# A change to a kernel

A Trainium2 kernel in raw Bass. Each change is traced through the code before it is run; then its result is given, and at the end why.

## The inputs

From the reference program:

~~~python
D_MODEL = 1024
BATCH = 1
SEQ = 1024
DEPTH = 1
CHUNK = 64
D_MLSTM = D_MODEL // 2
D_POOL = D_MODEL - D_MLSTM
N_HEADS = 4
HEAD_DIM = D_MLSTM // N_HEADS
CONV_WIDTH = 4
POOL_WINDOWS = (2, 4, 8, 16)
N_POOL_GROUPS = len(POOL_WINDOWS)
POOL_GROUP_DIM = D_POOL // N_POOL_GROUPS
N_EXPERT_GROUPS = 4
EXPERTS_PER_GROUP = 8
N_EXPERTS = N_EXPERT_GROUPS * EXPERTS_PER_GROUP
TOP_K = 2
D_EXPERT = D_MODEL // 2
MOE_BLOCK = 128
EPS = 1e-6
COL_U = 0
COL_V = COL_U + D_MLSTM
COL_O = COL_V + D_MLSTM
COL_I = COL_O + D_MLSTM
COL_F = COL_I + N_HEADS
COL_P = COL_F + N_HEADS
IN_COLS = COL_P + D_POOL
N_MIXERS = 3
N_HEADS_2 = 16
HEAD_DIM_2 = D_MODEL // N_HEADS_2
Q_BLOCK = 128
SG_CHUNK = 128
SG_WIDTH = D_MODEL
SG_GROUPS = 8
SG_GROUP_DIM = SG_WIDTH // SG_GROUPS
CONV_WIDTH_2 = 31
D_FF = 4 * D_MODEL
N_A = (DEPTH + 2) // N_MIXERS
N_B = (DEPTH + 1) // N_MIXERS
N_C = DEPTH // N_MIXERS
_drawn_inputs = setup_inputs
def setup_inputs(seed=0):
    out = dict(first_inputs(seed))
    for name, value in second_inputs(seed + 1).items():
        if name != "x":
            out[name + "_2"] = value
    return out
def setup_inputs(seed=0):
    import zlib
    import numpy as np
    out = dict(_drawn_inputs(seed))
    spreads = {}
    factors = {'b_igate': 200.0,
     'mlstm_norm_g': 3.845,
     'b_pool': 3.77,
     'b_router_group': 4.393,
     'b_router_expert': 4.141,
     'final_g': 2.733,
     'norm_mix_2': 7.982,
     'fox_q_norm_2': 8.0,
     'fox_k_norm_2': 8.0,
     'norm_mlp_2': 8.0}
    for name, (base, spread) in spreads.items():
        noise = np.random.default_rng([zlib.crc32(name.encode()), seed]).standard_normal(out[name].shape)
        drawn = base * np.exp(spread * noise) if base else spread * noise
        out[name] = jnp.asarray(drawn.astype(out[name].dtype))
    for name, factor in factors.items():
        out[name] = (out[name] * factor).astype(out[name].dtype)
    return out
~~~

## The kernel

This version passes the check below. Parts that the changes do not touch are left out, as marked.

~~~python
from contextlib import ExitStack
import concourse.bass as bass
from concourse import mybir
F32 = mybir.dt.float32
F32R = mybir.dt.float32r
I32 = mybir.dt.int32
U32 = mybir.dt.uint32
BF16 = mybir.dt.bfloat16
ALU = mybir.AluOpType
ACT = mybir.ActivationFunctionType
X = mybir.AxisListType.X
P = 128
S = 1024
D = 1024
TT = S // P
KT = D // P
HALF = 512
EPS = 1e-6
SHIFT_A, SCALE_A, GATE_A, SHIFT_F, SCALE_F, GATE_F = range(6)
# ... lines 20 to 31 left out
MAXB = S * 2 // P + NE
HF = 16
# ... lines 34 to 38 left out
def build(nc, a, out):
    top = ExitStack()
    with top:
        def sbuf(ctx, name, shape, dt=F32):
            return ctx.enter_context(nc.sbuf_tensor(name, shape, dt))
        sems = []
        def phase(f, *more, free=True):
            def sem(name):
                sems.append(nc.alloc_semaphore(name))
                return sems[-1]
            f(nc, a, sbuf, sem, psum, bank, ident, ones, mhalf, mods, *more)
            if free:
                nc.clear_and_free_semaphores(sems)
                nc.all_engine_barrier()
                sems.clear()
        psum = top.enter_context(nc.psum_tensor("psum", [P, 8, HALF], F32))
        bank = [psum[:, i, :] for i in range(8)]
        ident = sbuf(top, "ident", [P, P])
        ones = sbuf(top, "ones", [P, P])
        mhalf = sbuf(top, "minus_half", [P, 1])
        mods = nc.dram_tensor("modulation_rows", [12, D], F32, kind="Internal").ap()
        normed_dram = nc.dram_tensor("normed_rows", [S, D], F32, kind="Internal").ap()
        moe_dram = nc.dram_tensor("expert_rows", [MAXB * P, D], F32, kind="Internal").ap()
        f_dram = nc.dram_tensor("log_forget_sums", [HF, S], F32, kind="Internal").ap()
        heads_dram = nc.dram_tensor("heads_outputs", [D, S], F32, kind="Internal").ap()
        rows_dram = (nc.dram_tensor("decay_rows", [TT, HM * P], F32, kind="Internal").ap(),
                     nc.dram_tensor("inter_rows", [TT, HM * P], F32, kind="Internal").ap(),
                     nc.dram_tensor("state_decays", [1, TT * HM], F32, kind="Internal").ap())
        x1_dram = nc.dram_tensor("first_residual", [S, D], F32, kind="Internal").ap()
        x2_dram = nc.dram_tensor("second_residual", [S, D], F32, kind="Internal").ap()
        x3_dram = nc.dram_tensor("third_residual", [S, D], F32, kind="Internal").ap()
        parts = nc.dram_tensor("hidden_parts", [7, FF // (4 * P), P, 2, HALF], F32, kind="Internal").ap()
        stored = nc.alloc_semaphore("heads_stored")
        gated = nc.alloc_semaphore("w_out_gated")
        arena = (nc.sbuf_base + 31) // 32 * 32
        def place(name, kb, shape, dt=F32):
            return nc.alloc_sbuf_tensor_at(name, shape, dt, offset=arena + kb * 1024)
        grow = place("fox_gate_row", 34, [P, D])
        o_ahead = [place(f"fox_out_o_{k}", kb, [P, D]) for k, kb in enumerate((70, 78, 38, 46, 54, 62, 86))]
        w_ahead = [place(f"fox_w_out_{k}", kb, [P, D]) for k, kb in enumerate((74, 82, 42, 50, 58, 66))]
        with ExitStack() as xs:
# ... lines 80 to 93 stand in the diff
    w_in_pk = w_in.rearrange("(p k) n -> p k n", k=KT)
    DM = HM * P
    decay_dram, inter_dram, aprev_dram = rows_dram
    gl8, gm8, em8, oh, mem, io = chosen
    with ExitStack() as ctx:
# ... lines 99 to 138 left out
        xr = sgo
# ... lines 140 to 151 left out
        s_ma, s_ms, s_me, s_mw = [sem("m_" + n) for n in ("acc", "sums", "row", "stored")]
        s_x = [sem(f"y_x{n}") for n in range(4)]
        s_sq, s_e, s_rs, s_sc, s_h, s_tr, s_hh, s_hl = [sem("y_" + n) for n in
            ("square", "eps", "rstd", "scaled", "h", "turned", "h_high", "h_low")]
        idm = sem("y_ident")
        wq, wk = xr[:, 0, 0:DM].rearrange("p (h e) -> p h e", e=P), xr[:, 0, DM:2 * DM].rearrange("p (h e) -> p h e", e=P)
        wqT, wkT = xr[:, 1, 0:DM].rearrange("p (h e) -> p h e", e=P), xr[:, 1, DM:2 * DM].rearrange("p (h e) -> p h e", e=P)
# ... lines 159 to 161 left out
        r_z, r_abs, r_ln, r_ch, r_exp, r_st, r_tr, r_pk = [sem("g_" + n) for n in
            ("mask", "abs", "log", "chain", "exp", "stored", "turned", "columns")]
# ... lines 164 to 175 left out
        grow = wb[:, 1].rearrange("p k t -> p (k t)")
# ... lines 177 to 185 left out
        d_x, d_x1, d_xn = [[sem(f"d_{n}{u}") for u in range(2)] for n in ("x", "x1", "normed")]
# ... lines 187 to 207 left out
        def turned(t):
# ... lines 209 to 215 left out
        with nc.Block() as block:
            @block.sync
            def _(sp):
# ... lines 219 to 222 left out
                def x_tile(t):
# ... lines 224 to 226 left out
                    sp.dma_start(xr[:, t % 4, :], a["x"][0, t * P:(t + 1) * P, :]).then_inc(s_x[t % 4], 16)
# ... lines 228 to 259 left out
                sp.dma_start(spare[:, 3, :], a["norm1_g"].to_broadcast([P, D])).then_inc(s_gr, 16)
# ... lines 261 to 288 left out
                def rows(c):
                    if c >= 1:
                        sp.wait_ge(c_dl, 2 * c - 1)
                    sp.dma_start(negm, decay_dram[c:c + 1, :].to_broadcast([P, DM])).then_inc(d_neg, 16)
                    if c >= 1:
                        if c >= 2:
                            sp.wait_ge(c_qs, c - 1)
                        sp.dma_start(inter, inter_dram[c:c + 1, :].to_broadcast([P, DM])).then_inc(d_int, 16)
# ... lines 297 to 304 left out
                sp.dma_start(aprb[:], aprev_dram.to_broadcast([P, TT * HM])).then_inc(d_apr, 16)
                sp.wait_ge(s_lo, NT - 1)
                sp.dma_start(grow, mods[GATE_A:GATE_A + 1, :].to_broadcast([P, D])).then_inc(d_gate, 16)
# ... lines 308 to 312 left out
                sp.dma_start(shift2, mods[SHIFT_F:SHIFT_F + 1, :].to_broadcast([P, D])).then_inc(d_rows, 16)
# ... lines 314 to 320 left out
                sp.dma_start(scale2, mods[SCALE_F:SCALE_F + 1, :].to_broadcast([P, D])).then_inc(d_rows, 16)
                sp.wait_ge(o_wg, 8)
                sp.dma_start(gain2, a["norm2_g"].to_broadcast([P, D])).then_inc(d_rows, 16)
                sp.wait_ge(o_wl, 8)
                x_again(0)
                for i in range(1, TT + 2):
                    if i >= 2:
                        sp.wait_ge(n_x1, i - 1)
                        sp.dma_start(x1_dram[(i - 2) * P:(i - 1) * P, :], xt[:, i % 2, :]).then_inc(d_x1[i % 2], 16)
                    if 1 <= i < TT - 1:
                        rows(i + 1)
                    if i >= 2:
                        sp.wait_ge(n_xn, i - 1)
                        sp.dma_start(normed_dram[(i - 2) * P:(i - 1) * P, :], xn[:, i % 2, :]).then_inc(d_xn[i % 2], 16)
# ... lines 335 to 341 left out
            def _(pool):
                pool.memset(bt[:], 0.0).then_inc(z, 1)
                pool.memset(zrow[:], 0.0).then_inc(z, 1)
                pool.memset(ones[:], 1.0).then_inc(idm, 1)
                pool.memset(ident[:], 0.0).then_inc(idm, 1)
                pool.memset(mhalf[:], -0.5).then_inc(idm, 1)
# ... lines 348 to 354 left out
                for t in range(TT):
# ... lines 356 to 358 left out
                    pool.tensor_tensor(stat[:, t, 1:2], stat[:, t, 0:1], mhalf[:], ALU.pow).then_inc(s_rs, 1)
# ... lines 360 to 387 left out
                def decay_log(c):
# ... lines 389 to 392 left out
                    pool.tensor_tensor(d, by_head(negm), pk[:, c, 0, :].unsqueeze(2).to_broadcast([P, HM, P]), ALU.add).then_inc(c_dl, 1)
# ... lines 394 to 396 left out
                def skips(c):
# ... lines 398 to 400 left out
                    pool.tensor_tensor(b, u, pcol[:, 24:28].unsqueeze(2).to_broadcast([P, HM, P]), ALU.mult).then_inc(c_bp, 1)
# ... lines 402 to 404 left out
                    pool.tensor_tensor(o, o, pcol[:, 20:24].unsqueeze(2).to_broadcast([P, HM, P]), ALU.mult).then_inc(c_bp, 1)
                def gated_weights(n):
                    pool.wait_ge(d_wo[n], 16)
                    pool.tensor_tensor(wo_raw[n], wo_raw[n], grow, ALU.mult).then_inc(o_wg, 1)
# ... lines 409 to 441 left out
            def _(act):
# ... lines 443 to 456 left out
                def high(n):
# ... lines 458 to 625 left out
            def _(dve):
# ... lines 627 to 649 left out
                def low(n):
# ... lines 651 to 745 left out
                picks = [0]
# ... lines 747 to 770 left out
                for i in range(TT + 3):
                    y, n, lg = i - 1, i - 2, i - 3
                    b = n % 2
                    if 0 <= n < TT:
                        dve.wait_ge(o_mm, n + 1)
                        dve.wait_ge(d_x[b], 16 * (n // 2 + 1))
                        dve.tensor_tensor(xt[:, b, :], xt[:, b, :], psum[:, 5:7, :].rearrange("p b n -> p (b n)"), ALU.add).then_inc(n_x1, 1)
# ... lines 778 to 833 left out
                    if i < TT:
# ... lines 835 to 861 left out
                        dve.tensor_tensor(hn.rearrange("p (b h e) -> p b h e", b=2, h=2), num[:, :, :, 0:P],
                                          pairs(cst[:, 5, :]).unsqueeze(3).to_broadcast([P, 2, 2, P]), ALU.mult).then_inc(c_hn, 1)
# ... lines 864 to 866 left out
            def _(pe):
                def turn(t):
# ... lines 869 to 871 left out
                    if t >= 2:
                        pe.wait_ge(s_hl, t - 1)
                    for k in range(KT):
                        ins = pe.transpose(turned(t)[:, k, :], hrow[:, t % 2, k:D:KT], ident[:])
                    ins.then_inc(s_tr, 1)
# ... lines 877 to 924 left out
                pe.wait_ge(s_hl, 1)
# ... lines 926 to 931 left out
                pe.wait_ge(s_hl, 4)
# ... lines 933 to 940 left out
                pe.wait_ge(s_hl, TT)
# ... lines 942 to 995 left out
                for i in range(TT + 3):
# ... lines 997 to 1023 left out
                    if lg == TT - 1:
                        keep_busy(pe, bank[0], ident, 2)
                    if 0 <= lg < TT:
# ... lines 1027 to 1031 left out
                        pe.matmul(bank[7][:, 0:NG], ones[0:1, :], br[:], start=False, stop=True).then_inc(n_lg, 1)
                        if lg == TT - 1:
                            keep_busy(pe, bank[0], ident, 3)
# ... lines 1035 to 1056 left out
                    if n == 0:
                        keep_busy(pe, bank[7], ident, 2)
                    if n == TT - 1:
                        keep_busy(pe, bank[0], ident, 3)
# ... lines 1061 to 1073 left out
                    if i == 0:
                        pe.wait_ge(p_ev, 2 * HM)
                        keep_busy(pe, bank[7], ident, 6)
                    if i == 1:
                        keep_busy(pe, bank[7], ident, 3)
                    if i < TT:
                        pe.wait_ge(c_hn, i + 1)
# ... lines 1081 to 1087 stand in the diff
        bexp = sbuf(ctx, "block_expert", [1, MAXB], I32)
        npair = sbuf(ctx, "block_pairs", [1, 1], I32)
        WE = KT * DE
# ... lines 1091 to 1097 left out
        with ExitStack() as c2:
# ... lines 1099 to 1104 left out
            gg = sbuf(c2, "gated", [P, DE])
# ... lines 1106 to 1132 left out
            row = sbuf(c2, "slot_row_float", [P, 2, TT])
# ... lines 1134 to 1138 left out
            turned = psum[:, 0:2, :].rearrange("p b n -> p (b n)")
            s_ix, s_tr, s_hh, s_hl = [sem("b_" + n) for n in ("index", "turned", "h_high", "h_low")]
            s_wh, s_wl, s_us = [sem("b_" + n) for n in ("w_high", "w_low", "w_used")]
            s_sg, s_gg, s_gt, s_gh, s_gl, s_ob = [sem("b_" + n) for n in ("silu", "gated", "gatedT", "g_high", "g_low", "out_copied")]
            s_own, s_own2 = sem("b_carrier"), sem("b_carrier2")
            t_cz = sem("t_causal")
            t_gr, t_fg, t_wq = sem("t_row_vectors"), sem("t_row_gain"), sem("t_w_qkv")
            s_last = sem("b_last_stores")
            s_om = sem("b_out_scaled")
            grow = late[:, 0:D]
            w_pk = a["fox_w_in_2"][0].rearrange("(p k) n -> p k n", k=KT)
            s_x = [sem("b_gather0"), sem("b_gather1")]
            s_out = [sem("b_store0"), sem("b_store1")]
            t_c, t_cm, t_rk, t_ch, t_bt, t_be, t_np, t_row, t_oh, t_sl, t_st, t_go, t_ex, t_x1, t_tob = [sem("t_" + n) for n in
                ("consts", "before_mask", "ranks", "chain", "experts_turned", "block_experts", "pairs", "rows", "onehots", "slots", "slots_ready", "gate_in", "exps", "residual", "block_tokens")]
            HW_ = WE // 2
            def over(x, n):
                return x.unsqueeze(len(x.shape)).to_broadcast([*x.shape, n])
# ... lines 1157 to 1182 left out
            with nc.Block() as block:
                @block.sync
                def _(sp):
# ... lines 1186 to 1192 left out
                    sp.wait_ge(t_np, 1)
                    for s, kind in enumerate(("gate", "up")):
# ... lines 1195 to 1202 stand in the diff
                        with sp.If(e_now != e_before):
                            for kind in kinds:
# ... lines 1205 to 1223 left out
                    for g in range(3):
                        sp.dma_start(w_qkv[:, :, g * P:(g + 1) * P], w_pk[:, 0:4, g * D:g * D + P]).then_inc(t_wq, 16)
# ... lines 1226 to 1233 stand in the diff
                    pool.memset(before[:], 1.0).then_inc(t_cm, 1)
                    pool.wait_ge(t_cm, 2)
# ... lines 1236 to 1247 left out
                    for m in range(3):
                        if m == 2:
                            pool.wait_ge(t_np, 1)
                            pool.wait_ge(s_tr, 1)
                        pool.tensor_copy(idx[:, m % 2:m % 2 + 1], slots[:, m:m + 1]).then_inc(s_ix, 1)
                        pool.wait_ge(s_ix, m + 1)
                        pool.indirect_dma_start(xg[:, m % 2, :], None, normed_dram,
                                                bass.IndirectOffsetOnAxis(ap=idx[:, m % 2:m % 2 + 1], axis=0)).then_inc(s_x[m % 2], 16)
                    def gather(n, u, left):
                        if left >= 2:
                            v = 1 - u
                            pool.wait_ge(s_tr, n + 2)
# ... lines 1260 to 1262 left out
                            pool.indirect_dma_start(xg[:, v, :], None, normed_dram,
                                                    bass.IndirectOffsetOnAxis(ap=idx[:, v:v + 1], axis=0)).then_inc(s_x[v], 16)
                    def evacuate(n, u, left):
                        if left >= 1:
                            pool.wait_ge(s_ob, n + 2)
                            pool.tensor_tensor(ob[:, u, :], ob[:, u, :], grow, ALU.mult).then_inc(s_om, 1)
                        if left >= 2:
# ... lines 1270 to 1272 left out
                            pool.dma_start(moe_dram[bass.ds(n * P, P), :], ob[:, u, :]).then_inc(s_out[u], 16)
                    def step(n, u, left):
                        gather(n, u, left)
# ... lines 1276 to 1282 stand in the diff
                    pool.tensor_copy(idb[:], ident[:]).then_inc(t_cz, 1)
                    pool.wait_ge(t_cz, 2)
                    pool.affine_select(out=cf, in_=cf, compare_op=ALU.is_ge, fill=-NEG, base=0,
# ... lines 1286 to 1291 stand in the diff
                    for u in range(2):
                        pool.wait_ge(s_out[u], n_pairs * 16)
# ... lines 1294 to 1297 left out
                def _(pe):
                    pe.sem_inc(s_ob, 1)
                    def turn(u):
                        for k in range(KT):
                            ins = pe.transpose(bank[k // 4][:, (k % 4) * P:(k % 4 + 1) * P], xg[:, u, k:D:KT], ident[:])
                        ins.then_inc(s_tr, 1)
# ... lines 1304 to 1326 left out
                    keep_busy(pe, bank[7], ident, 5)
# ... lines 1328 to 1335 left out
                    keep_busy(pe, bank[7], ident, 5)
                    pe.wait_ge(s_x[0], 16)
                    turn(0)
                    keep_busy(pe, bank[7], ident, 2)
                    pe.wait_ge(s_hl, 1)
                    project(bank[2], 0, 0)
                    keep_busy(pe, bank[7], ident, 4)
# ... lines 1343 to 1348 left out
                    keep_busy(pe, bank[7], ident, 3)
                    def products(n, u, left):
                        if left >= 1:
                            pe.wait_ge(s_hl, n + 2)
# ... lines 1353 to 1358 left out
                        if left == 0:
                            keep_busy(pe, bank[7], ident, 2)
# ... lines 1361 to 1375 left out
                    keep_busy(pe, bank[7], ident, 5)
                @block.scalar
                def _(act):
                    def high_h(m):
                        act.wait_ge(s_tr, m + 1)
                        if not isinstance(m, int) or m >= 1:
                            act.wait_ge(s_hl, m)
                        act.activation(hTh[:].rearrange("p k t -> p (k t)"), turned, ACT.Copy).then_inc(s_hh, 1)
                    act.wait_ge(t_go, 2)
                    act.activation(gex[:], gex[:], ACT.Exp).then_inc(t_ex, 1)
                    act.activation(ed[:], ed[:], ACT.Exp).then_inc(t_ex, 1)
                    split_high(act, "gate", 0, 0, 0)
                    high_h(0)
                    split_high(act, "up", 0, 1, 1)
                    act.wait_ge(s_us, 2)
                    act.activation(sg[:], bank[2], ACT.Silu).then_inc(s_sg, 1)
# ... lines 1392 to 1394 left out
                    def step(n, u, left):
# ... lines 1396 to 1416 left out
                        if left == 0:
                            act.wait_ge(s_om, n)
                            act.sem_inc(s_own2, 1)
                            act.dma_start(moe_dram[bass.ds(n * P - P, P), :], ob[:, 1 - u, :]).then_inc(s_last, 16)
                            act.wait_ge(s_ob, n + 2)
                            act.sem_inc(s_own2, 1)
                            act.dma_start(moe_dram[bass.ds(n * P, P), :], ob[:, u, :]).then_inc(s_last, 16)
# ... lines 1424 to 1426 left out
                def _(dve):
                    def low_h(m):
                        dve.wait_ge(s_hh, m + 1)
                        dve.tensor_tensor(hTl[:].rearrange("p k t -> p (k t)"), turned,
                                          hTh[:].rearrange("p k t -> p (k t)").bitcast(F32), ALU.subtract).then_inc(s_hl, 1)
                    def gated(m, s):
# ... lines 1433 to 1454 left out
                    link(dve.tensor_tensor(rank[:], bank[0][:, 0:TT * NE].rearrange("p (t e) -> p t e", e=NE), starts[:].unsqueeze(1).to_broadcast([P, TT, NE]), ALU.add))
                    dve.wait_ge(t_bt, 2)
                    dve.tensor_copy(bexp[:], bank[2][0:1, 0:MAXB]).then_inc(t_be, 1)
                    link(dve.tensor_tensor(t3[:], oh[:], rank[:].unsqueeze(1).to_broadcast([P, 2, TT, NE]), ALU.mult))
                    link(dve.tensor_reduce(row[:], t3[:], X, ALU.add))
                    link(dve.tensor_scalar(blk[:], row[:], 1.0 / P, 0.5 / P - 0.5, ALU.mult, ALU.add))
                    link(dve.tensor_scalar(blk[:], blk[:], WHOLE, None, ALU.add))
                    link(dve.tensor_scalar(blk[:], blk[:], WHOLE, float(P), ALU.subtract, ALU.mult))
                    dve.tensor_tensor(pos[:], row[:], blk[:], ALU.subtract).then_inc(t_row, 1)
                    dve.tensor_tensor(ohb[:], iblk[:].unsqueeze(1).unsqueeze(1).to_broadcast([P, 2, TT, MAXB]), over(blk[:], MAXB), ALU.is_equal).then_inc(t_oh, 1)
                    dve.wait_ge(t_row, 1)
                    for k in range(2):
                        dve.tensor_tensor(ohp[:, k], ipos[:].unsqueeze(1).to_broadcast([P, TT, P]), over(pos[:, k], P), ALU.is_equal).then_inc(t_oh, 1)
# ... lines 1468 to 1473 left out
                    dve.tensor_copy(rows_i[:], row[:]).then_inc(t_ch, 1)
# ... lines 1475 to 1481 left out
                    link(dve.reciprocal(gate2[:, :, 0], er[:]))
                    link(dve.tensor_tensor(gate2[:, :, 1], gate2[:, :, 0], ed[:], ALU.mult))
# ... lines 1484 to 1486 left out
                    gated(0, 1)
                    low_h(1)
                    split_low(dve, "gate", 2, 0)
                    def step(n, u, left):
# ... lines 1491 to 1498 left out
                        if left >= 1:
                            gated(n + 1, up_at(n + 1))
                        if left >= 2:
                            split_low(dve, "gate", gate_at(n + 2), 1 - u, (0,))
# ... lines 1503 to 1509 stand in the diff
                    over_blocks(dve, step)
def keep_busy(pe, out, ident, n):
    for _ in range(n):
        ins = pe.matmul(out.rearrange("p (j t) -> p j t", t=P), ident[:], ident[:].unsqueeze(1).to_broadcast([P, HALF // P, P]), start=True, stop=True)
    return ins
def split_mm(pe, out, stationary, moving, start, stop):
    (sh, sl), (mh, ml) = stationary, moving
# ... lines 1517 to 1523 stand in the diff
        hTh = sbuf(outer, "fox_hT_high", [P, KT, S], F32R)
        hTl = sbuf(outer, "fox_hT_low", [P, KT, S], F32R)
        with ExitStack() as c2:
# ... lines 1527 to 1546 left out
            F = late[:, 0:2 * S].rearrange("p (h s) -> p h s", h=2)
            pe_ = late[:, 2 * S:2 * S + 11 * P]
            po_ = late[:, 2 * S + 11 * P:2 * S + 26 * P]
            o = late[:, 2 * S + 26 * P:3 * S + 26 * P]
# ... lines 1551 to 1559 left out
            qs.append(sbuf(c2, "q_stacked_odd", [P, 2, S], F32R))
            kh.append(sbuf(c2, "k_high_twice_odd", [P, 2, S], F32R))
            kl.append(sbuf(c2, "k_low_odd", [P, 2, S], F32R))
# ... lines 1563 to 1573 stand in the diff
            s_wf, s_wfh, s_wfl, s_lz, s_ft, s_fx, s_fa, s_fe, s_fl, s_fm, s_fs, s_fst = [sem("v_" + n) for n in
                ("wforget", "high", "low", "logits", "turned", "rows", "abs", "exp", "ln", "log_forget", "sums", "stored")]
            s_la = sem("v_last")
            turned = [psum[:, b:b + 2, :].rearrange("p b (k t) -> p (b k) t", t=P) for b in (0, 2)]
# ... lines 1578 to 1612 left out
            with nc.Block() as block:
                @block.sync
                def _(sp):
# ... lines 1616 to 1621 left out
                    def forget(i, h):
                        if i >= 1:
                            sp.wait_ge(s_add, 16 * (i - 1) + 8 * h + 8)
                        sp.dma_start(F[:, h, :], f_dram[2 * i + h:2 * i + h + 1, :].to_broadcast([P, S])).then_inc(s_f[h], 16)
                    def residual(t):
                        if t >= 3:
                            sp.wait_ge(s_tr, t - 2)
                        sp.dma_start(xr[t % 3], x1_dram[t * P:(t + 1) * P, :]).then_inc(s_x1[t % 3], 16)
                    def forget_half(c):
                        at = slice(c * HALF, (c + 1) * HALF)
                        sp.wait_ge(s_fs, c + 1)
                        sp.dma_start(f_dram[:, at], fr[:, 1, :]).then_inc(s_fst, 16)
# ... lines 1634 to 1636 left out
                        for h in range(2):
                            sp.dma_start(F[:, h, at], f_dram[h:h + 1, at].to_broadcast([P, HALF])).then_inc(s_f[h], 16)
                    def store(t):
                        sp.wait_ge(s_xo, t + 1)
                        sp.dma_start(x2_dram[t * P:(t + 1) * P, :], zr[:, t % 2, :]).then_inc(s_xs[t % 2], 16)
# ... lines 1642 to 1668 left out
                    for i in range(PAIRS):
# ... lines 1670 to 1675 left out
                        if i == PAIRS - 1:
                            sp.wait_ge(s_pj, 2 * NT)
                            sp.dma_start(grow[:], mods[6 + GATE_A:7 + GATE_A, :].to_broadcast([P, D])).then_inc(s_wa, 16)
                            for k in range(6):
                                sp.dma_start(w_ahead[k][:], w_out[k * P:(k + 1) * P, :]).then_inc(s_wa, 16)
                            sp.wait_ge(s_st, 16 * (PAIRS - 1))
                            for k in range(7):
                                sp.dma_start(o_ahead[k][:], o_dram[k * P:(k + 1) * P, :]).then_inc(s_ah, 16)
                        sp.wait_ge(s_o, 8 * i + 8)
                        sp.dma_start(o_dram[i * P:(i + 1) * P, :], o[:]).then_inc(s_st, 16)
                    sp.wait_ge(s_ah, 112)
                @block.gpsimd
                def _(pool):
                    def gather(t):
                        if t >= 2:
                            pool.wait_ge(s_x2, t - 1)
                        for k, r in enumerate((r0, r1)):
                            pool.indirect_dma_start(r[:, t % 2, :], None, moe_dram,
                                                    bass.IndirectOffsetOnAxis(ap=rows_i[:, k, t:t + 1], axis=0)).then_inc(s_g[k][t % 2], 16)
                    def rstd(t):
# ... lines 1696 to 1701 left out
                        pool.tensor_tensor(stat[:, t, 2:4], stat[:, t, 0:2], mhalf[:].to_broadcast([P, 2]), ALU.pow).then_inc(s_rt, 1)
                    def root(m):
# ... lines 1704 to 1708 left out
                        pool.tensor_tensor(ss[:, m % 2, :], ss[:, m % 2, :], mhalf[:].to_broadcast([P, 8]), ALU.pow).then_inc(s_rq, 1)
                    def clear_even():
                        pool.memset(kl[0][:].bitcast(F32), 0.0).then_inc(s_c, 1)
                    def clear_odd():
                        for u in range(2):
                            pool.wait_ge(s_xs[u], 16 * (TT // 2))
                        pool.memset(kl[1][:].bitcast(F32), 0.0).then_inc(s_kz, 1)
# ... lines 1716 to 1743 left out
                        root(n // 2 + 3)
                        root(n // 2 + 4)
# ... lines 1746 to 1756 stand in the diff
                        if c >= 1:
                            pe.wait_ge(s_fx, c)
# ... lines 1759 to 1761 left out
                    def project(q, ks):
# ... lines 1763 to 1767 left out
                        if i == 0:
                            pe.wait_ge(s_hl, t + 1)
# ... lines 1770 to 1779 left out
                    def logits(n, u):
# ... lines 1781 to 1785 left out
                        if j == 0:
                            pe.wait_ge(s_hl, TT)
# ... lines 1788 to 1798 left out
                        pe.matmul(bank[b + c // HALF][:, m - P:m], idb[:], cm[:], start=False, stop=True).then_inc(s_lg, 1)
# ... lines 1800 to 1836 left out
                    def turn_batch(m):
# ... lines 1838 to 1843 left out
                        pe.wait_ge(s_qn, m + 1)
                        for x in range(2):
# ... lines 1846 to 1854 stand in the diff
                    turn_rows(2)
                    keep_busy(pe, bank[7], ident, 1)
                    project(1, range(0, 8))
                    turn_rows(3)
                    keep_busy(pe, bank[7], ident, 2)
# ... lines 1860 to 2014 left out
                def _(act):
# ... lines 2016 to 2040 left out
                    def copy_out(n):
# ... lines 2042 to 2045 left out
                        if g == 0 and h == 0 and i >= 1:
                            act.wait_ge(s_st, 16 * i)
# ... lines 2048 to 2083 left out
                    def out_rows(t):
                        act.wait_ge(s_rt, t + 1)
                        act.wait_ge(s_xn, t + 1)
                        act.activation(zr[:, t % 2, :], zr[:, t % 2, :], ACT.Copy, scale=stat[:, t, 2:3]).then_inc(s_xo, 1)
                    def high_rows(t):
                        act.wait_ge(s_tr, t + 1)
                        act.activation(hTh[:, :, t * P:(t + 1) * P], turned[t % 2], ACT.Copy).then_inc(s_hh, 1)
                    def square_joined(t):
# ... lines 2092 to 2094 left out
                        act.activation(junk[:], xr[t % 3], ACT.Square, scale=D ** -0.5, accum_out=stat[:, t, 0:1]).then_inc(s_sq1, 1)
# ... lines 2096 to 2105 left out
                    def high_forget():
                        act.wait_ge(s_wf, 32)
# ... lines 2108 to 2113 stand in the diff
                    square_joined(1)
                    square_final(1)
# ... lines 2116 to 2287 left out
                def _(dve):
# ... lines 2289 to 2292 left out
                    def forgotten(n, u):
# ... lines 2294 to 2306 left out
                        dve.tensor_tensor_reduce(probs(n, u), psum[:, b:b + 2, :].rearrange("p b n -> p (b n)")[:, 0:width], F[:, h, 0:width],
# ... lines 2308 to 2349 left out
                    def normed(m):
# ... lines 2351 to 2354 left out
                        dve.tensor_tensor(at, at, ss[:, m % 2, :].unsqueeze(2).to_broadcast([P, 8, DH]), ALU.mult).then_inc(s_qn, 1)
                    def low_batch(m):
# ... lines 2357 to 2365 left out
                        if m == 4:
                            dve.wait_ge(s_kz, 1)
# ... lines 2368 to 2373 left out
                    def first_result(t):
# ... lines 2375 to 2377 left out
                        dve.scalar_tensor_tensor(xr[t % 3], r0[:, t % 2, :], gate2[:, t, 0:1], xr[t % 3], ALU.mult, ALU.add).then_inc(s_mg, 1)
                    def second_result(t):
                        dve.wait_ge(s_g[1][t % 2], 16 * (t // 2) + 16)
                        dve.wait_ge(s_mg, t + 1)
                        dve.scalar_tensor_tensor(xr[t % 3], r1[:, t % 2, :], gate2[:, t, 1:2], xr[t % 3], ALU.mult, ALU.add).then_inc(s_x2, 1)
                    def final_scaled(t):
# ... lines 2384 to 2386 left out
                        dve.tensor_tensor(zr[:, t % 2, :], xr[t % 3], final, ALU.mult).then_inc(s_z, 1)
                    def low_rows(t):
                        dve.wait_ge(s_hh, t + 1)
                        dve.tensor_tensor(hTl[:, :, t * P:(t + 1) * P], turned[t % 2], hTh[:, :, t * P:(t + 1) * P].bitcast(F32), ALU.subtract).then_inc(s_hl, 1)
# ... lines 2391 to 2399 stand in the diff
                            dve.wait_ge(s_fst, 16 * c)
                        dve.tensor_scalar(fr[:, 0, :], bank[7][0:HF, :], fb[:], None, ALU.add).then_inc(s_fx, 1)
# ... lines 2402 to 2419 left out
                        dve.wait_ge(s_gain, 64)
                        dve.tensor_scalar(gq[:, 2:3], gq[:, 0:1], -DH ** -0.5, None, ALU.mult).then_inc(s_gn, 1)
# ... lines 2422 to 2427 stand in the diff
                    final_scaled(0)
                    first_result(1)
# ... lines 2430 to 2436 stand in the diff
                    second_result(2)
                    low_weights(1)
                    low_forget()
                    final_scaled(2)
# ... lines 2441 to 2453 stand in the diff
                    final_scaled(4)
                    first_result(5)
# ... lines 2456 to 2458 left out
                    sums(0)
                    final_scaled(5)
# ... lines 2461 to 2472 stand in the diff
                    v_low(3)
# ... lines 2474 to 2486 stand in the diff
                    forget_abs(0)
                    low_batch(0)
# ... lines 2489 to 2493 left out
                    normed(2)
# ... lines 2495 to 2501 left out
                    normed(3)
# ... lines 2503 to 2533 left out
                    normed(4)
# ... lines 2535 to 2561 left out
                    normed(5)
# ... lines 2563 to 2699 left out
def fox_out_mlp(nc, a, sbuf, sem, psum, bank, ident, ones, mhalf, mods, place, x2_dram, o_dram, x3_dram, parts, s_st, s_wg, grow, o_ahead, w_ahead, out):
# ... lines 2701 to 2720 left out
    xr = [place(f"x3_rows{i}", kb, [P, D]) for i, kb in enumerate((70, 74, 78, 58))]
# ... lines 2722 to 2800 left out
        before = [b for b in range(c) if bank_of(b) == bank_of(c)]
        return before[-1] if before else None
    def unit_before(i):
        before = [b for b in range(i) if unit_bank[b] == unit_bank[i]]
# ... lines 2805 to 2808 left out
        at = slice(t * P, (t + 1) * P)
# ... lines 2810 to 2863 left out
    with nc.Block() as block:
# ... lines 2865 to 3426 left out
        def _(dve):
            def gated(k):
# ... lines 3429 to 3458 left out
            def low_unit(kind, t, i):
                high, low = unit_dest(kind, t)
# ... lines 3461 to 3467 left out
            def low_part(n, p):
# ... lines 3469 to 3472 left out
                high = ring[slot_of(c)][:, 0]
                dve.tensor_tensor(ring[slot_of(c)][:, 1], part(n, p), high.bitcast(F32), ALU.subtract).then_inc(s_al, 1)
            def low_sum(n, p):
# ... lines 3476 to 3479 left out
                high = ring[slot_of(c)][:, 0]
# ... lines 3481 to 3744 left out
~~~

## The check

Each version is built for the chip and then run in the instruction-level simulator with its race detector on. The run must end, and the outputs must be finite and agree with the reference within bounds. A version can fail by a data race, a semaphore race, a deadlock, NaN or inf, wrong values, a read of memory that it has not written, or a refusal by the build. The simulator fills memory that was never written with NaN and refuses most reads of bytes that still belong to an earlier tile.

## Change 1, to the kernel above

~~~diff
--- before.py
+++ after.py
@@ -80,14 +80,17 @@
             chosen = (sbuf(xs, "group_logits", [P, TT, 8]), sbuf(xs, "group_max", [P, TT, 8]), sbuf(xs, "expert_max", [P, TT, 8]),
                       sbuf(xs, "expert_onehot", [P, 2, TT, NE], BF16), sbuf(xs, "membership", [P, TT, NE], BF16), sbuf(xs, "iota_32", [P, NE]))
             phase(mixer, x1_dram, normed_dram, moe_dram, rows_dram, chosen)
+            late_at = (nc.sbuf_base + 31) // 32 * 32
             late = sbuf(xs, "late_rows", [P, LATE])
+            picks = nc.alloc_sbuf_tensor_at("shift_picks", [32 + KT, D], F32R, offset=late_at + 12 * D)
+            shift_parts = nc.alloc_sbuf_tensor_at("shift_parts", [32 + KT, P], F32R, offset=late_at + 24 * D + 4 * P)
             rows_i = sbuf(xs, "slot_rows", [P, 2, TT], I32)
             gate2 = sbuf(xs, "token_gates", [P, TT, 2])
             w_qkv = sbuf(xs, "w_qkv", [P, KT // 2, 3 * P])
             idb = sbuf(xs, "ident_bf16", [P, P], BF16)
             cm = sbuf(xs, "causal_bf16", [P, P], BF16)
-            phase(moe, x1_dram, normed_dram, moe_dram, late, rows_i, gate2, w_qkv, idb, cm, chosen)
-            phase(attention, x1_dram, moe_dram, x2_dram, f_dram, heads_dram, late, rows_i, gate2, w_qkv, idb, cm, stored, gated, grow, o_ahead, w_ahead, free=False)
+            phase(moe, x1_dram, normed_dram, moe_dram, late, rows_i, gate2, w_qkv, idb, cm, chosen, picks)
+            phase(attention, x1_dram, moe_dram, x2_dram, f_dram, heads_dram, late, rows_i, gate2, w_qkv, idb, cm, stored, gated, grow, o_ahead, w_ahead, picks, shift_parts, free=False)
         phase(fox_out_mlp, place, x2_dram, heads_dram, x3_dram, parts, stored, gated, grow, o_ahead, w_ahead, out)
 def mixer(nc, a, sbuf, sem, psum, bank, ident, ones, mhalf, mods, x1_dram, normed_dram, moe_dram, rows_dram, chosen):
     w_in = a["w_in"][0]
@@ -1081,7 +1084,7 @@
                         for h in range(HM):
                             ins = pe.transpose(bank[2][:, h * P:(h + 1) * P], hn[:, h * P:(h + 1) * P], ident[:])
                         ins.then_inc(c_h, 1)
-def moe(nc, a, sbuf, sem, psum, bank, ident, ones, mhalf, mods, x1_dram, normed_dram, moe_dram, late, rows_i, gate2, w_qkv, idb, cm, chosen):
+def moe(nc, a, sbuf, sem, psum, bank, ident, ones, mhalf, mods, x1_dram, normed_dram, moe_dram, late, rows_i, gate2, w_qkv, idb, cm, chosen, picks):
     gl8, gm8, em8, oh, mem, io = chosen
     with ExitStack() as ctx:
         slots = sbuf(ctx, "slots", [P, MAXB + 1], I32)
@@ -1195,8 +1198,9 @@
                         sp.wait_ge(s_wl, 2 * s + 2)
                         load(sp, kind, e1)
                     for n, row in enumerate((mods[GATE_F:GATE_F + 1, :], a["final_g"].rearrange("(o n) -> o n", o=1), a["norm_mix_2"],
-                                             mods[6 + SHIFT_A:7 + SHIFT_A, :], mods[6 + SCALE_A:7 + SCALE_A, :])):
-                        sp.dma_start(late[:, n * D:(n + 1) * D], row.to_broadcast([P, D])).then_inc(t_gr, 16)
+                                             mods[6 + SCALE_A:7 + SCALE_A, :])):
+                        at = n + n // 3
+                        sp.dma_start(late[:, at * D:(at + 1) * D], row.to_broadcast([P, D])).then_inc(t_gr, 16)
                     def expert(m):
                         return sp.value_load(bexp[0:1, bass.ds(m, 1)], min_val=0, max_val=NE - 1)
                     def follow(kinds, at, e_before, e_now):
@@ -1226,8 +1230,11 @@
                     sp.wait_ge(t_fg, 2)
                     for t in range(2):
                         sp.dma_start(late[:, (4 + t) * D:(5 + t) * D], x1_dram[t * P:(t + 1) * P, :]).then_inc(t_x1, 16)
+                    sp.wait_ge(t_cz, 5)
+                    for r in (0, 32):
+                        sp.dma_start(late[:, 6 * D + r:6 * D + r + KT], mods[6 + SHIFT_A:7 + SHIFT_A, :].rearrange("o (p k) -> (o p) k", k=KT)).then_inc(t_x1, 16)
                     sp.wait_ge(t_wq, 48)
-                    sp.wait_ge(t_x1, 32)
+                    sp.wait_ge(t_x1, 64)
                 @block.gpsimd
                 def _(pool):
                     pool.memset(onesb[:], 1.0).then_inc(t_cm, 1)
@@ -1276,7 +1283,7 @@
                         evacuate(n, u, left)
                     for u in range(2):
                         pool.dma_start(moe_dram[u * P:u * P + 1, :], x1_dram[0:1, :]).then_inc(s_out[u], 16)
-                    pool.wait_ge(t_gr, 80)
+                    pool.wait_ge(t_gr, 64)
                     pool.tensor_tensor(late[:, 4 * D:5 * D], late[:, 4 * D:5 * D], late[:, 2 * D:3 * D], ALU.mult).then_inc(t_fg, 1)
                     cf = late[:, 6 * D:6 * D + P]
                     pool.memset(cf, 0.0).then_inc(t_cz, 1)
@@ -1286,6 +1293,11 @@
                                        pattern=[[-1, P]], channel_multiplier=1).then_inc(t_cz, 1)
                     pool.wait_ge(t_cz, 3)
                     pool.tensor_copy(cm[:], cf).then_inc(t_cz, 1)
+                    pool.wait_ge(t_cz, 4)
+                    pool.memset(late[:, 6 * D:6 * D + 32 + KT], 0.0).then_inc(t_cz, 1)
+                    for r, n in ((0, 32), (32, KT)):
+                        pool.tensor_copy(picks[r:r + n, :].rearrange("p (k t) -> p k t", t=P),
+                                         ident[r:r + n, r:r + KT].unsqueeze(2).to_broadcast([n, KT, P])).then_inc(t_cz, 1)
                     pool.wait_ge(t_fg, 1)
                     pool.tensor_tensor(late[:, 2 * D:3 * D], late[:, 2 * D:3 * D], late[:, 4 * D:5 * D], ALU.add).then_inc(t_fg, 1)
                     n_pairs = over_blocks(pool, step)
@@ -1503,7 +1515,7 @@
                             low_h(n + 2)
                             split_low(dve, "gate", gate_at(n + 2), 1 - u, (1,))
                         if left == 0:
-                            dve.wait_ge(t_gr, 80)
+                            dve.wait_ge(t_gr, 64)
                             dve.wait_ge(s_us, down_at(n, left) * 2 + 2)
                             dve.wait_ge(s_out[u], n * 8 + (16 - 8 * u))
                             dve.tensor_tensor(ob[:, u, :], psum[:, 5:7, :].rearrange("p b n -> p (b n)"), grow, ALU.mult).then_inc(s_ob, 1)
@@ -1517,7 +1529,7 @@
     pe.matmul(out, sh, mh, start=start, stop=False)
     pe.matmul(out, sh, ml, start=False, stop=False)
     return pe.matmul(out, sl, mh, start=False, stop=stop)
-def attention(nc, a, sbuf, sem, psum, bank, ident, ones, mhalf, mods, x1_dram, moe_dram, x2_dram, f_dram, o_dram, late, rows_i, gate2, w, idb, cm, s_st, s_wg, grow, o_ahead, w_ahead):
+def attention(nc, a, sbuf, sem, psum, bank, ident, ones, mhalf, mods, x1_dram, moe_dram, x2_dram, f_dram, o_dram, late, rows_i, gate2, w, idb, cm, s_st, s_wg, grow, o_ahead, w_ahead, picks, shift_parts):
     w_pk = a["fox_w_in_2"][0].rearrange("(p k) n -> p k n", k=KT)
     w_out = a["fox_w_out_2"][0]
     with ExitStack() as outer:
@@ -1563,11 +1575,13 @@
             pTh = sbuf(c2, "probsT_high", [P, 2, HALF], F32R)
             pTl = sbuf(c2, "probsT_low", [P, 2, HALF], F32R)
             rows = (slice(0, DH), slice(DH, P))
-            final, fgain, fshift = [late[:, n * D:(n + 1) * D] for n in range(1, 4)]
+            final, fgain = [late[:, n * D:(n + 1) * D] for n in range(1, 3)]
+            shift_cols = late[:, 6 * D:6 * D + 32 + KT]
             xr = (late[:, 4 * D:5 * D], late[:, 5 * D:6 * D], x3rd[:])
             s_mg, s_x2, s_z, s_sq1, s_sq2, s_v1, s_v2, s_rt = [sem("j_" + n) for n in
                 ("first_result", "second_residual", "final_scaled", "square", "squares", "eps", "second_eps", "rstd")]
-            s_xn, s_sh, s_tr, s_hh, s_hl, s_xo, s_kz = [sem("j_" + n) for n in ("normed", "shifted", "turned", "high", "low", "out", "zeroed")]
+            s_xn, s_tr, s_hh, s_hl, s_xo, s_kz = [sem("j_" + n) for n in ("normed", "turned", "high", "low", "out", "zeroed")]
+            s_ct, s_ch, s_cl = sem("j_shift_turned"), sem("j_shift_high"), sem("j_shift_low")
             s_g = [[sem(f"j_gather{k}{u}") for u in range(2)] for k in range(2)]
             s_x1 = [sem(f"j_x1_{u}") for u in range(3)]
             s_xs = [sem("j_store0"), sem("j_store1")]
@@ -1746,11 +1760,15 @@
                 @block.tensor
                 def _(pe):
                     def turn_rows(t):
-                        pe.wait_ge(s_sh, t + 1)
+                        pe.wait_ge(s_xn, t + 1)
                         if t >= 2:
                             pe.wait_ge(s_hl, t - 1)
                         for k in range(KT):
-                            ins = pe.transpose(turned[t % 2][:, k, :], xr[t % 3][:, k:D:KT], ident[:])
+                            pe.transpose(turned[t % 2][:, k, :], xr[t % 3][:, k:D:KT], ident[:])
+                        if t == 0:
+                            pe.wait_ge(s_cl, 1)
+                        for hf in range(2):
+                            ins = pe.matmul(bank[2 * (t % 2) + hf], shift_parts[:], picks[:, hf * HALF:(hf + 1) * HALF], start=False, stop=True)
                         ins.then_inc(s_tr, 1)
                     def turn_forget(c):
                         pe.wait_ge(s_lz, 4 * c + 4)
@@ -1846,9 +1864,10 @@
                             for u in range(2):
                                 ins = pe.transpose(bank[5 + z % 2][:, (2 * x + u) * P:(2 * x + u + 1) * P], qk[:, 2 * (m % 2) + u, x * P:(x + 1) * P], ident[:])
                         ins.then_inc(s_t, 1)
-                    keep_busy(pe, bank[7], ident, 15)
+                    pe.transpose(bank[6][0:32 + KT, 0:P], shift_cols, ident[:]).then_inc(s_ct, 1)
+                    keep_busy(pe, bank[7], ident, 14)
                     turn_rows(0)
-                    keep_busy(pe, bank[7], ident, 5)
+                    keep_busy(pe, bank[7], ident, 4)
                     project(0, range(0, 8))
                     keep_busy(pe, bank[7], ident, 1)
                     turn_rows(1)
@@ -2108,6 +2127,8 @@
                         for m in range(2):
                             ins = act.activation(wh[:, 4 * m:4 * m + 4, W3:W3 + HF], wf[:, 4 * m:4 * m + 4, :], ACT.Copy)
                         ins.then_inc(s_wfh, 1)
+                    act.wait_ge(s_ct, 1)
+                    act.activation(shift_parts[:], bank[6][0:32 + KT, 0:P], ACT.Copy).then_inc(s_ch, 1)
                     high_weights(0)
                     square_joined(0)
                     square_final(0)
@@ -2391,9 +2412,6 @@
                     def scaled_rows(t):
                         dve.wait_ge(s_rt, t + 1)
                         dve.scalar_tensor_tensor(xr[t % 3], zr[:, t % 2, :], stat[:, t, 3:4], fgain, ALU.mult, ALU.mult).then_inc(s_xn, 1)
-                    def shifted_rows(t):
-                        dve.wait_ge(s_xn, t + 1)
-                        dve.tensor_tensor(xr[t % 3], xr[t % 3], fshift, ALU.add).then_inc(s_sh, 1)
                     def forget_rows(c):
                         dve.wait_ge(s_ft, c + 1)
                         if c >= 1:
@@ -2422,6 +2440,8 @@
                     def gated(k):
                         dve.wait_ge(s_wa, 112)
                         dve.tensor_tensor(w_ahead[k][:], w_ahead[k][:], grow[:], ALU.mult).then_inc(s_wg, 1)
+                    dve.wait_ge(s_ch, 1)
+                    dve.tensor_tensor(shift_parts[32:32 + KT, :], bank[6][32:32 + KT, 0:P], shift_parts[32:32 + KT, :].bitcast(F32), ALU.subtract).then_inc(s_cl, 1)
                     low_weights(0)
                     first_result(0)
                     second_result(0)
@@ -2430,7 +2450,6 @@
                     second_result(1)
                     final_scaled(1)
                     scaled_rows(0)
-                    shifted_rows(0)
                     first_result(2)
                     scaled_rows(1)
                     low_rows(0)
@@ -2441,13 +2460,10 @@
                     first_result(3)
                     second_result(3)
                     final_scaled(3)
-                    shifted_rows(1)
                     scaled_rows(2)
-                    shifted_rows(2)
                     scaled_rows(3)
                     low_rows(1)
                     v_low(0)
-                    shifted_rows(3)
                     query_gain()
                     first_result(4)
                     second_result(4)
@@ -2461,12 +2477,10 @@
                     scaled_rows(4)
                     normed(0)
                     first_result(6)
-                    shifted_rows(4)
                     scaled_rows(5)
                     v_low(2)
                     low_rows(3)
                     second_result(6)
-                    shifted_rows(5)
                     final_scaled(6)
                     first_result(7)
                     low_rows(4)
@@ -2474,13 +2488,11 @@
                     second_result(7)
                     scaled_rows(6)
                     final_scaled(7)
-                    shifted_rows(6)
                     low_rows(5)
                     v_low(4)
                     sums(1)
                     forget_rows(0)
                     scaled_rows(7)
-                    shifted_rows(7)
                     low_rows(6)
                     normed(1)
                     v_low(5)
~~~

### Trace

1. Hunks in order.
- build: `late_at`; `picks` [40,1024] F32R at `late_at + 12*D` bytes; `shift_parts` [40,128] F32R at `late_at + 24*D + 4*P`; both passed on.
- moe signature gains `picks`.
- moe SP: four row loads on `t_gr`, column block `at = n + n // 3`; the shift row is dropped.
- moe SP: wait `t_cz` 5, two DMAs into `late[:, 6D+r : 6D+r+8]` on `t_x1`; final wait 64.
- moe Pool: `t_gr` 64; wait `t_cz` 4, memset of `late[:, 6D:6D+40]`, two copies into `picks`.
- moe DVE: `t_gr` 64.
- attention: `fshift` and `s_sh` go; `shift_cols`, `s_ct`, `s_ch`, `s_cl` come.
- `turn_rows`: waits `s_xn`; two `start=False` matmuls after eight transposes.
- PE: transpose into `bank[6]`; shorter `keep_busy`.
- ACT: copy into `shift_parts`.
- DVE: subtract on partitions 32 to 39; `shifted_rows` and its eight calls go.

2. Aliases. `12*D` bytes is fp32 column 3072 = 3D, so `picks` (4096 bytes) covers `late[:, 3D:4D]`, the old `fshift` block. `24*D + 512` bytes is column 6144+128, so `shift_parts` covers 6272 to 6399, just past `cf` (6144 to 6271). `o` ends at 3S+26P = 6400, so `late` holds it. No new space is taken, and `late_at` uses the same rounding as `arena`.

3. Row loads. n = 0,1,2,3 gives at = 0,1,2,4: gate, final, norm, scale at 4D as the Pool product `late[:, 4D:5D]` expects. Block 3 gets no DMA. Four times 16 is 64, matching both waits.

4. `t_cz` count. memset `cf` 1, `idb` copy 2, `affine_select` 3, `cm` copy 4, new memset 5, `picks` copies 6 and 7. The memset overwrites part of `cf`, which the `cm` copy reads; `pool.wait_ge(t_cz, 4)` orders it. Could `sp.wait_ge(t_cz, 5)` be met by a `picks` copy finishing before the memset? No wait stands between those three instructions. The Trainium skill, "GPSIMD Engine Reference", says each Q7 core works through its share of consecutive instructions in order, and that an instruction completes when all eight cores are done. Every core's share of the memset therefore precedes its share of the copies, so any fifth increment implies the memset is done.

5. Shift DMAs. The source view is [128, 8], element (p,k) = shift[8p+k]; destinations are columns 0 to 7 and 32 to 39 of `shift_cols`, disjoint. Columns 8 to 31 stay zero. `t_x1` gets four DMAs and the single printed wait is the full 64. The phase ends in `all_engine_barrier`, so attention reads landed data.

6. `picks`. r=0: partitions 0 to 31 get ident[p, k] for k 0 to 7, so rows 0 to 7 are one-hot per 128-column block and rows 8 to 31 zero. r=32: partitions 32 to 39 get ident[32+j, 32+k]. All 40 rows are written under the name `picks`. Input and output start on the same partition, 0 or 32, both in SBUF, so Pool may touch them. A Pool copy with an F32R output is new; the printed `kl` memsets use a bitcast, which reflects memset only, and the Trainium skill does not say whether Pool's copy may write float32r.

7. `shift_parts`. The transpose of [128,40] gives `bank[6][0:40, 0:128]`: row k = shift[8m+k], rows 32+k the same. It follows the barrier, so the bank is free. ACT waits `s_ct`, writes all 40 rows rounded. DVE waits `s_ch` and replaces rows 32 to 39 by PSUM minus high: one PSUM input, one SBUF input, all from partition 32. ACT's bank read has ended before DVE's starts. Later PE writes to `bank[6]` follow `pe.wait_ge(s_cl, 1)` inside `turn_rows(0)`; the `keep_busy` between targets bank 7.

8. Product. out[m, n] = sum over r of shift_parts[r,m] times picks[r,n]; for column block k this is high plus low of shift[8m+k]. K = 40 on both operands, M = 128, N = 512. The transpose of `xr[:, k:D:KT]` puts feature 8m+k at partition m, block k. `bank[2*(t%2)+hf]` holds blocks 4hf to 4hf+3: t=0 banks 0,1; t=1 banks 2,3; t=7 banks 2,3, matching `turned`. The arithmetic equals the removed add.

9. Accumulation bits: does the `start=False` matmul add on all 512 columns? Each bank takes four fp32 transposes, columns 0, 128, 256, 384. The Trainium skill, "PSUM — Partial Sum Buffer", says a `first_mm` write clears the bits of the whole bank on the quadrants it writes, an fp32 transpose sets the bits of its own outputs, and a matmul without the flag overwrites where the bit is clear. The `transpose` calls carry no start argument. If each were lowered with `first_mm`, only the last block per bank would keep its bits, and blocks 0 to 2 and 4 to 6 would become shift alone. If lowered without it, an fp32 transpose onto set bits would be expected to add to stale data, yet the passing code rewrites `turned[t%2]` four times and `bank[7]`-style full-bank writers leave bits set; passing therefore needs either clearing or a non-accumulating transpose. The same skill page names packed transposes, all with the first flag, as safe only because nothing accumulates afterwards; it grants never-accumulating behaviour through clearing the bank's bits. Both stated forms clear the bank, so the sequence on bank 0 is: k=0 clear, set 0 to 127; k=1 clear, set 128 to 255; k=2; k=3 leaves 384 to 511 set. The matmul then adds on block 3 and overwrites blocks 0 to 2. Six of eight blocks of `hTh`/`hTl` lose the normed rows, finite and wrong, from t=0.

10. Removed `shifted_rows`. It carried `dve.wait_ge(s_xn, t+1)` and the `s_sh` increment. PE now waits `s_xn` directly, which covers its read of `xr`. `residual(t)` refills `xr` after `s_tr`, still the last thing in `turn_rows`; matmuls complete in order on PE, so `s_tr` covers the transposes. `final_scaled(t+2)` rewrites `zr[:, t%2]`, read by `scaled_rows(t)`; its waits are left out, though `out_rows` waits `s_xn` t+1 and the store chain follows it. Other users of `s_sh` are not printed.

11. Alias lifetime. `picks` lies in columns 3072 to 4095, inside `pe_` (2048 to 3455) and `po_` (3456 to 5375); `shift_parts` lies in `o` (5376 to 6399). The last read is now PE's matmul in `turn_rows(7)`. `logits` waits `s_hl` TT, which follows `s_tr` 8, and `probs` follow the logits. The waits on the first `o` write are left out; it depends on those probabilities by data flow. The first `F` loads touch columns 0 to 2047 only.

12. Deadlock. PE's first transpose waits on nothing, ACT then DVE follow, `s_cl` rises before DVE's other work. In moe, Pool reaches `t_cz` 5 before `over_blocks` without waiting on SP's tail. The chain has no cycle.

13. Weighing. Counts, layouts and orderings close on printed lines. Open points are the Pool float32r write (a possible refusal, unsupported by anything printed) and step 9. The latter holds on every schedule if transposes clear bank bits as the stated rule has it, and the simulator follows those bits. The forecast is finite wrong values through the attention projections; a pass would need transposes that overwrite without clearing.

Verdict before the run: it gives wrong values (chance of passing: 36 in 100).

### Result

The version failed with a data race.

~~~text
RaceCondition: Serialization hazard (Pool instruction with Q7 core 2 reading SBUF partitions 32-47 then Pool instruction with Q7 core 0 reading SBUF partitions 32-47): the earlier instruction completes at semaphore $126 >= 32 and engine Pool has only waited for $126 >= 16 when the current instruction issues; two Q7 cores both reading, or both writing, the same 16 SBUF partitions at the same time can corrupt data and hang the Pool engine (seen on trn2 hardware). Make the Pool engine wait for the earlier instruction's completion before it issues the current one.
Earlier instruction:
I-4754 :  PL DMACopy out=[dt.float32@gathered_set:[[2048, 128], [1, 1024]]] in=[dt.float32@normed_rows_set:[[1024, 1024], [1, 1024]], dt.int32@block_index_set:[[2, 128], [1, 1]], R[Pool_last_index_4752]] queue=qPoolDynamic mode=Copy oob_is_err=True cce_op=AluOpType.bypass single_packet=False ant_dge_precooked=False  update:S[b_gather0]+=16
Current instruction:
I-4770 :  PL TensorCopy out=[dt.float32r@shift_picks_4398_set+32768:[[1024, 8], [1, 1024]]] in=[dt.float32@ident_set+4128:[[128, 8], [1, 8], [0, 128]]]  update:S[t_causal]++1
~~~

## Trying a fix

The message pairs the `idx` read of an `indirect_dma_start` on `s_x[0]` (I-4754) with the second `picks` copy (I-4770). The third gather raises `b_gather0` from 16 to 32, and Pool has waited only for 16. That gather reads all 128 partitions, with Q7 core 2 on 32 to 47. The copy with `r` = 32 starts at partition 32, where cores are counted from zero, so core 0 reads `ident` rows 32 to 39. The line `for r, n in ((0, 32), (32, KT))` sets this off. The same copy also follows the 128-partition memset and the product on `t_fg` without a wait, and the next `t_fg` sum follows it likewise. A repair can use waits on every such neighbour, or one instruction starting at partition 0. The latter suits all neighbours: `ident[p, k] + ident[p, 32 + k]` gives every wanted row.

~~~diff
--- before.py
+++ after.py
@@ -1296,7 +1296,7 @@
                     pool.wait_ge(t_cz, 4)
                     pool.memset(late[:, 6 * D:6 * D + 32 + KT], 0.0).then_inc(t_cz, 1)
-                    for r, n in ((0, 32), (32, KT)):
-                        pool.tensor_copy(picks[r:r + n, :].rearrange("p (k t) -> p k t", t=P),
-                                         ident[r:r + n, r:r + KT].unsqueeze(2).to_broadcast([n, KT, P])).then_inc(t_cz, 1)
+                    pool.tensor_tensor(picks[:].rearrange("p (k t) -> p k t", t=P),
+                                       ident[0:32 + KT, 0:KT].unsqueeze(2).to_broadcast([32 + KT, KT, P]),
+                                       ident[0:32 + KT, 32:32 + KT].unsqueeze(2).to_broadcast([32 + KT, KT, P]), ALU.add).then_inc(t_cz, 1)
                     pool.wait_ge(t_fg, 1)
                     pool.tensor_tensor(late[:, 2 * D:3 * D], late[:, 2 * D:3 * D], late[:, 4 * D:5 * D], ALU.add).then_inc(t_fg, 1)
~~~

Operands start at partition 0, so core 2 keeps partitions 32 to 47 in this instruction and its neighbours, closing the hazard on both sides. Rows 0 to 7 and 32 to 39 stay one-hot, rows 8 to 31 zero. `t_cz` now ends at 6; the printed SP wait needs 5. The main risk is step 9: if each transpose clears its bank's bits, the later `start=False` matmuls overwrite three of four blocks, and wrong values were hidden by this race. Chance of passing: 48 in 100.

The patched version stopped with an error in the simulator.

~~~text
RuntimeError: I-6500: start=False matmul into psum outside an open accumulation group in that PSUM bank (none started, already stopped, or the data belongs to another group): missing start=True?
~~~

### A second try, on top of the first

The Pool race is gone; the first cause and patch held for it, and a second fault that it hid now shows. I-6500 is a `start=False` matmul with no open group in its bank. That is likely the first bank write of the shift product in `turn_rows(0)`, the only printed form added by the change: eight `pe.transpose` calls precede it, none opening a group that it can join. This is the ground of step 9. The added `start=False, stop=True` line set it off. A repair can open one group per bank over all 512 columns, then add four blocks before it stops. The shift product can open it with `start=True`. The blocks must accumulate, so they become matmuls of `xr[t % 3][:, k:D:KT]` against `ident`, which gives the same turned values.

~~~diff
--- before.py
+++ after.py
@@ -1764,10 +1764,10 @@
                         if t >= 2:
                             pe.wait_ge(s_hl, t - 1)
-                        for k in range(KT):
-                            pe.transpose(turned[t % 2][:, k, :], xr[t % 3][:, k:D:KT], ident[:])
                         if t == 0:
                             pe.wait_ge(s_cl, 1)
                         for hf in range(2):
-                            ins = pe.matmul(bank[2 * (t % 2) + hf], shift_parts[:], picks[:, hf * HALF:(hf + 1) * HALF], start=False, stop=True)
+                            pe.matmul(bank[2 * (t % 2) + hf], shift_parts[:], picks[:, hf * HALF:(hf + 1) * HALF], start=True, stop=False)
+                        for k in range(KT):
+                            ins = pe.matmul(turned[t % 2][:, k, :], xr[t % 3][:, k:D:KT], ident[:], start=False, stop=k % 4 == 3)
                         ins.then_inc(s_tr, 1)
                     def turn_forget(c):
~~~

Each bank gets one start over 512 columns, which sets every bit, then four 128-column additions with the stop on the last; nothing clears the bits between. `s_tr` still rises after the final PE write, so `xr`, `turned` and `picks` keep their guards. The `s_cl` wait comes earlier but depends only on ACT and DVE work at their heads. Risks are the group check over partial columns, rounding of the float32 identity product, and a further hidden race. Chance of passing: 77 in 100.

The patched version passed the check.

The runs confirm both causes; the patched version was not run on a chip. It cures both faults, and the row add that the change removed stays out. The first cause's "product on `t_fg` without a wait" is wrong: `pool.wait_ge(t_cz, 4)` stands between. "Likely" in the second names the matmul by inference; the pass bears it out, since the second patch edits only `turn_rows`. Its claim that the `s_cl` wait "depends only on ACT and DVE work" is wrong: the ACT copy waits for `s_ct`, which PE's own transpose of `shift_cols` raises. That transpose stands before `turn_rows(0)` on PE, so the earlier wait makes no cycle. The blocks give up `pe.transpose` and come after the shift product, so at `t == 0` they too now wait for `s_cl`; "the same turned values" is shown only within the check's bounds.

## Why change 1 failed

Two Q7 cores may not both read, or both write, the same 16 SBUF partitions at once, by the race message; cores count from the operand's start partition. Before the change the printed Pool operands after the gathers started at partition 0, so each group stayed with one core. The hazard is real on trn2: corrupt data or a hung Pool engine.

The second rule, which the simulator enforces by the second message: a `start=False` matmul, written as those of this kernel are, needs an open group in its bank. The removed vector add needed none.

The trace in hindsight. Step 6 fell short at "Input and output start on the same partition, 0 or 32, both in SBUF, so Pool may touch them." That holds as a test of what Pool can reach, but it does not show that the copy is safe beside its neighbours. No step looked back along the Pool queue as far as the gathers, where no `pool.wait_ge(s_x[0], 32)` is printed before the copies. Step 13's "Counts, layouts and orderings close on printed lines" is therefore false for orderings. The float32r doubt closed: the copy was built.

Step 9 picked out the right lines but forecast finite wrong values; the simulator refused the matmul for want of an open group. Its "Both stated forms clear the bank" overreaches: the Trainium skill, "PSUM — Partial Sum Buffer", gives the clearing whatever the flag for 1- or 2-byte transposes, and these are fp32. The refusal came in attention, after the moe phase, so step 13 would have had to rank it second.

To carry over. When a change adds a Pool compute instruction, count its cores from the start partition of each operand. List the earlier Pool instructions, indirect DMAs included, that Pool has not waited for, and the later ones that Pool issues before it waits for the new one. If one of them reads the same 16 partitions that the new one reads, or writes the same 16 that it writes, from another core, and no explicit drain of Pool (a barrier that drains it included) stands between the two, the pair is a hazard, even when both only read. When it adds a `start=False` matmul, name the instruction that opened the group in that bank and check that nothing has stopped it.
